# A change to a kernel

A Trainium2 kernel in Tile for eight cores. Each change is traced through the code before it is run; then its result is given, and at the end why.

## The inputs

From the reference program:

~~~python
D_MODEL = 2048
BATCH = 1
SEQ = 512
DEPTH = 1
HEAD_DIM = 128
BLOCK = 128
EPS = 1e-6
A_PATTERNS = ((128, 1), (512, 4), (2048, 16))
A_GROUPS = 3
A_HEADS_PER_GROUP = 4
A_HEADS = A_GROUPS * A_HEADS_PER_GROUP
A_OUT = A_HEADS_PER_GROUP * HEAD_DIM
B_Q_HEADS = 8
B_KV_HEADS = 2
B_WINDOW = 128
B_OUT = B_Q_HEADS * HEAD_DIM
C_HEADS = 4
C_OUT = C_HEADS * 2 * HEAD_DIM
N_MEM = 256
M_HEADS = 4
M_OUT = M_HEADS * HEAD_DIM
N_BRANCH = 4
BRANCH_WIDTHS = (A_OUT, B_OUT, C_OUT, M_OUT)
BRANCH_TOTAL = A_OUT + B_OUT + C_OUT + M_OUT
QK_A_Q, QK_A_K, QK_B_Q, QK_B_K, QK_C_Q, QK_C_K, QK_M_Q, QK_M_K = 0, 1, 2, 3, 4, 5, 6, 7
N_QK_NORMS = 8
N_LAMBDA_VECS = 4
D_IN = sum(IN_SIZES)
kernel_name = "hybrid_dilated_swa_diff_memory_gated"
_drawn_inputs = setup_float32
def setup_float32(seed: int = 0) -> dict:
    key = jax.random.key(0)
    ks = jax.random.split(key, 13)
    f = jnp.float32
    nrm = jax.random.normal
    x = nrm(ks[0], (BATCH, SEQ, D_MODEL), f)
    mem = nrm(ks[1], (BATCH, N_MEM, D_MODEL), f)
    norm_g = 1.0 + 0.02 * nrm(ks[2], (DEPTH, D_MODEL), f)
    w_in = nrm(ks[3], (DEPTH, D_MODEL, D_IN), f) * (D_MODEL ** -0.5)
    b_gate = 0.1 * nrm(ks[4], (DEPTH, N_BRANCH, D_MODEL), f)
    qk_gain = 1.0 + 0.02 * nrm(ks[5], (DEPTH, N_QK_NORMS, HEAD_DIM), f)
    sinks = 0.5 * nrm(ks[6], (DEPTH, B_Q_HEADS), f)
    lam = 0.1 * nrm(ks[7], (DEPTH, N_LAMBDA_VECS, HEAD_DIM), f)
    subln_g = 1.0 + 0.02 * nrm(ks[8], (DEPTH, 2 * HEAD_DIM), f)
    mem_norm_g = 1.0 + 0.02 * nrm(ks[9], (DEPTH, D_MODEL), f)
    w_mem_kv = nrm(ks[10], (DEPTH, D_MODEL, 2 * M_HEADS * HEAD_DIM), f) * (D_MODEL ** -0.5)
    row_scale = jnp.concatenate([jnp.full((w,), w ** -0.5, f) for w in BRANCH_WIDTHS])
    w_branch = nrm(ks[11], (DEPTH, BRANCH_TOTAL, D_MODEL), f) * row_scale[None, :, None]
    w_out = nrm(ks[12], (DEPTH, D_MODEL, D_MODEL), f) * (D_MODEL ** -0.5)
    return {"x": x, "mem": mem, "norm_g": norm_g, "w_in": w_in, "b_gate": b_gate,
            "qk_gain": qk_gain, "sinks": sinks, "lam": lam, "subln_g": subln_g,
            "mem_norm_g": mem_norm_g, "w_mem_kv": w_mem_kv, "w_branch": w_branch, "w_out": w_out}
def setup_float32(seed=0):
    import zlib
    import numpy as np
    out = dict(_drawn_inputs(seed))
    spreads = {}
    factors = {'norm_g': 5.199,
     'b_gate': 5.198,
     'qk_gain': 7.945,
     'sinks': 5.99,
     'subln_g': 8.0,
     'mem_norm_g': 8.0}
    for name, (base, spread) in spreads.items():
        noise = np.random.default_rng([zlib.crc32(name.encode()), seed]).standard_normal(out[name].shape)
        drawn = base * np.exp(spread * noise) if base else spread * noise
        out[name] = __import__('jax').numpy.asarray(drawn.astype(out[name].dtype))
    for name, factor in factors.items():
        out[name] = (out[name] * factor).astype(out[name].dtype)
    return out
def setup_inputs():
    return {k: jnp.asarray(v).astype(jnp.bfloat16) for k, v in setup_float32(0).items()}
~~~

## The kernel

This version passes the check below.

~~~python
import numpy as np
import concourse.bass as bass
from concourse import mybir
from concourse.libnrt import (
    PhysicalAddress,
    get_dma_mask_from_physical,
    logical_to_physical_core_id,
)
BF = mybir.dt.bfloat16
F16 = mybir.dt.float16
F32 = mybir.dt.float32
A = mybir.AluOpType
AF = mybir.ActivationFunctionType
AX = mybir.AxisListType
GROUPS = [list(range(8))]
D = 2048
KT = 16
EPS = 1e-6
SCALE = 128.0**-0.5
LAM_INIT = 0.2
NEG = -1e30
BIG = 3e38
OFF_AQ, OFF_AK, OFF_AV = 0, 1536, 3072
OFF_BQ, OFF_BK, OFF_BV = 4608, 5632, 5888
OFF_CQ, OFF_CK, OFF_CV = 6144, 7168, 8192
OFF_MQ = 9216
OFF_ZA, OFF_ZB, OFF_ZC, OFF_ZM = 9728, 10240, 11264, 12288
OFF_G = 12800
def input_shard_spec():
    return {}
def _tables():
    out = np.zeros((2, 128, 3072), np.float32)
    q = np.arange(128)
    for s in range(2):
        delta = 1 - 2 * s
        def seg(j, keys, own, lo):
            base = 2 * (keys[None, :] - j[:, None])
            dist = -(base + (0 if own else delta))
            return np.where((dist >= 0) & (dist <= lo), base, NEG)
        parts = []
        for lim in (1 << 20, 127):
            parts += [seg(q, np.arange(128), True, lim), seg(q, np.arange(128), False, lim)]
            parts += [seg(128 + q, np.arange(256), True, lim), seg(128 + q, np.arange(256), False, lim)]
        for u in range(2):
            parts += [seg(2 * q + u, np.arange(256), True, 128), seg(2 * q + u, np.arange(256), False, 128)]
            d4 = 4 * (q[None, :] - q[:, None])
            parts.append(np.where(d4 <= 0, d4, NEG))
            parts.append(np.where((d4 <= 0) & (d4 % 16 == 0), d4, NEG))
        out[s] = np.concatenate(parts, axis=1)
    return out
def _core_vec():
    out = np.zeros((8, 8), np.float32)
    for c in range(8):
        p, s = c // 2, c % 2
        sl = [2.0 ** (-2 * (p + 1)), 2.0 ** -(2 * p + 1), 2.0 ** -(2 * p + 2)]
        out[c, 0:3] = sl
        out[c, 3:6] = [(1 - 2 * s) * v for v in sl]
    return out
def kernel(tc, ins, outs):
    import ml_dtypes
    from contextlib import ExitStack
    nc = tc.nc
    out_d = outs[0][0]
    pid = nc.partition_id()
    p = pid // 2
    s = pid % 2
    w_in = ins["w_in"][0].rearrange("(k q) c -> q k c", q=128)
    w_mem = ins["w_mem_kv"][0].rearrange("(k q) c -> q k c", q=128)
    w_br = ins["w_branch"][0].rearrange("(k q) c -> q k c", q=128)
    w_o = ins["w_out"][0].rearrange("(k q) c -> q k c", q=128)
    x_par = ins["x"][0].rearrange("(j two) d -> two j d", two=2)
    mem = ins["mem"][0]
    tab_d = nc.inline_tensor(_tables().astype(ml_dtypes.bfloat16), name="dist_tab")
    cv_d = nc.inline_tensor(_core_vec(), name="core_vec")
    with ExitStack() as st:
        cp = st.enter_context(tc.sbuf_pool(name="cp", bufs=1))
        wp = st.enter_context(tc.sbuf_pool(name="wp", bufs=1))
        tp = st.enter_context(tc.sbuf_pool(name="tp", bufs=1))
        pp = st.enter_context(tc.psum_pool(name="pp", bufs=1))
        def ps_proj(name="pj"):
            return pp.tile([128, 512], F32, name=name, tag="pj", bufs=3)
        def ps_ss(name="ss"):
            return pp.tile([128, 512], F32, name=name, tag="ss", bufs=1)
        def ps_sc(name="sc"):
            return pp.tile([128, 512], F32, name=name, tag="sc", bufs=2)
        def ps_t(name="pt", dtype=F16):
            return pp.tile([128, 8, 128], dtype, name=name, tag="pt", bufs=1)
        def ps_o(name="po"):
            return pp.tile([128, 256], F32, name=name, tag="po", bufs=1)
        xr = [tp.tile([128, D], BF, name=f"xr{b}", tag="xr", bufs=2) for b in range(2)]
        for b, lo, hi in ((0, 0, 1024), (0, 1024, 2048), (1, 0, 2048)):
            nc.sync.dma_start(
                out=xr[b][:, lo:hi],
                in_=x_par[bass.ds(s, 1), b * 128 : b * 128 + 128, lo:hi].rearrange("o j d -> (o j) d"),
            )
        nc.scalar.preload_act_table_set("natural_log_exp_and_others")
        vrow = cp.tile([48, 128], BF, name="vrow")
        nc.sync.dma_start(out=vrow[0:16, :], in_=ins["norm_g"][0].rearrange("(k q) -> k q", q=128))
        nc.sync.dma_start(out=vrow[16:32, :], in_=ins["mem_norm_g"][0].rearrange("(k q) -> k q", q=128))
        nc.sync.dma_start(out=vrow[32:40, :], in_=ins["qk_gain"][0])
        for dt in range(2):
            nc.sync.dma_start(
                out=vrow[40 + 4 * dt : 44 + 4 * dt, :], in_=ins["b_gate"][0][:, bass.ds(pid * 256 + dt * 128, 128)]
            )
        queue = []
        def stream(out, in_, depth=2):
            ins_ = nc.sync.dma_start(out=out, in_=in_).ins
            if len(queue) >= depth:
                tc.add_manual_dep(
                    ins_,
                    queue[-depth],
                    mybir.DependencyInfo(mybir.DependencyClass.Sync, mybir.DependencyReason.DATA),
                    reason="queue depth",
                )
            queue.append(ins_.name)
        def wload(name, parts):
            t = wp.tile([128, KT, 256], BF, name=name, tag="w", bufs=6)
            c = 0
            for src, off, n in parts:
                stream(t[:, :, c : c + n], src[:, :, bass.ds(off, n)])
                c += n
            return t
        wcv = wload("wcv", [(w_in, OFF_CV + p * 256, 256)])
        wck = wload("wck", [(w_in, OFF_CK + p * 256, 256)])
        wcq = wload("wcq", [(w_in, OFF_CQ + p * 256, 256)])
        cv = cp.tile([128, 8], F32, name="cv")
        nc.sync.dma_start(out=cv[:], in_=cv_d[bass.ds(pid, 1), :].to_broadcast([128, 8]))
        wbq = wload("wbq", [(w_in, OFF_BQ + p * 256, 256)])
        wg = {}
        wg[2] = wload("wg2", [(w_in, OFF_G + 2 * D + pid * 256, 256)])
        raw = tp.tile([128, 3072], BF, name="raw", tag="raw")
        stream(raw[:], tab_d[bass.ds(s, 1), :, :].rearrange("o q f -> (o q) f"))
        lamr = tp.tile([128, 512], BF, name="lamr", tag="yo", bufs=2)
        nc.sync.dma_start(
            out=lamr[:], in_=ins["lam"][0:1, :, :].rearrange("o a b -> o (a b)").to_broadcast([128, 512])
        )
        snk16 = cp.tile([128, 2], BF, name="snk16")
        nc.sync.dma_start(out=snk16[:], in_=ins["sinks"][0:1, bass.ds(p * 2, 2)].to_broadcast([128, 2]))
        sub16 = cp.tile([128, 256], BF, name="sub16")
        nc.sync.dma_start(out=sub16[:], in_=ins["subln_g"][0:1, :].to_broadcast([128, 256]))
        wbkv = wload("wbkv", [(w_in, OFF_BK + (p // 2) * 128, 128), (w_in, OFF_BV + (p // 2) * 128, 128)])
        from concourse.masks import make_identity
        id16 = cp.tile([128, 128], F16, name="id16")
        idb = cp.tile([128, 128], BF, name="idb")
        make_identity(nc, id16[:])
        make_identity(nc, idb[:])
        ones = cp.tile([128, 128], BF, name="ones")
        nc.vector.memset(ones[:], 1.0 / 128)
        wsrc = tp.tile([128, 512], BF, name="wsrc", tag="sq", bufs=2)
        nc.vector.memset(wsrc[:], 1.0)
        wps = ps_sc("wps")
        for n in range(13):
            nc.tensor.matmul(wps[:], ones[:], wsrc[:], start=n == 0, stop=n == 12)
        epst = cp.tile([128, 1], F32, name="epst")
        nc.vector.memset(epst[:], EPS)
        hall = cp.tile([128, 2, KT, 256], F16, name="hall")
        cm = cp.tile([128, 1024], F16, name="cm")
        co = cp.tile([128, 1024], F16, name="co")
        bm = cp.tile([128, 256], F16, name="bm")
        bkv = cp.tile([128, 4, 256], F16, name="bkv")
        mm = cp.tile([128, 256], F16, name="mm")
        mo = cp.tile([128, 256], F16, name="mo")
        am_x = cp.tile([128, 512], F16, name="am_x")
        ao = cp.tile([128, 512], F16, name="ao")
        rc = wp.tile([128, 8, 512], BF, name="rc")
        rb = wp.tile([128, 8, 512], BF, name="rb")
        ra = wp.tile([128, 8, 512], BF, name="ra")
        coll = ExitStack()
        cc = coll.enter_context(
            tc.collective(
                replica_groups=GROUPS,
                shared_outs=[hall[:, 1, :, :], co[:], bkv[:], mo[:], ao[:], rc[:], rb[:], ra[:]],
                sems=8,
            )
        )
        sems = list(cc.sems)
        def pair_swap(cc, recv, dst, src, ns):
            n = None
            for arm in tc.SwitchCoreId([mybir.EngineType.Pool], n=256):
                ph = int(arm) % 128
                to = logical_to_physical_core_id(arm.logical ^ 1, arm.node_id_4, trn_type="TRN2")
                pa = PhysicalAddress.from_phys(to)
                mask = get_dma_mask_from_physical(ph, to)
                n = bin(mask).count("1") if n is None else n
                assert n == bin(mask).count("1")
                cc.remote_dma(dst, src, remote_sem=recv, pid=pa.pnc, routing_id=pa.rid, dma_engine_mask=mask)
            cc.wait_inc(recv, n, acquire=[dst], expected_ns=ns)
        def quad_gather(cc, recv, dst, src, ns):
            for arm in tc.SwitchCoreId([mybir.EngineType.Pool], n=256):
                c = arm.logical % 4
                total = 0
                for d in range(4):
                    to = logical_to_physical_core_id(arm.logical - c + d, arm.node_id_4, trn_type="TRN2")
                    pa = PhysicalAddress.from_phys(to)
                    cc.remote_dma(
                        dst[:, 2 * ((c ^ d) & 1) + c // 2, :], src, remote_sem=recv, pid=pa.pnc, routing_id=pa.rid,
                        dma_engine_mask=get_dma_mask_from_physical(int(arm) % 128, to),
                    )
                    total += bin(get_dma_mask_from_physical(to, int(arm) % 128)).count("1")
                cc.wait_inc(recv, total, acquire=[dst], expected_ns=ns)
        def all_gather(cc, recv, dst, src, pat="R q f -> S q R f"):
            inc = cc.remote_dma_broadcast_einops(dst, src, remote_sem=recv, repeat=pat)
            cc.wait_inc(recv, inc, acquire=[dst])
        vt = cp.tile([128, 48], F32, name="vt")
        vq = cp.tile([128, 8], F32, name="vq")
        bg = cp.tile([128, 8], F32, name="bg")
        def behind(ins_, first):
            tc.add_manual_dep(
                ins_.ins,
                first.ins.name,
                mybir.DependencyInfo(mybir.DependencyClass.NoSync, mybir.DependencyReason.DATA),
                reason="issue order",
            )
        def row_rstd(src, act_only=False):
            ssq = cp.tile([128, 2], F32, name="ssq", bufs=3)
            h = tp.tile([128, D], F16, name="h", tag="h", bufs=2)
            r = cp.tile([128, 1], F32, name="r", bufs=3)
            first = None
            if act_only:
                first = nc.scalar.activation(h[:], src[:], AF.Square, accum_out=r[:])
            else:
                nc.scalar.activation(h[:, 1024:2048], src[:, 1024:2048], AF.Square, accum_out=ssq[:, 0:1])
                nc.vector.tensor_tensor_reduce(
                    h[:, 0:1024], src[:, 0:1024], src[:, 0:1024], 1.0, 0.0, A.mult, A.add, ssq[:, 1:2]
                )
                nc.vector.tensor_tensor(r[:], ssq[:, 0:1], ssq[:, 1:2], A.add)
            nc.scalar.activation(r[:], r[:], AF.Ln, bias=epst[:], scale=1.0 / D)
            last = nc.scalar.activation(r[:], r[:], AF.Exp, scale=-0.5)
            return r, h, first, last
        def norm_transpose(src, rh, goff, put, after=None):
            r, h, _, last = rh
            for half in range(2):
                cols = slice(half * 1024, half * 1024 + 1024)
                one = nc.vector.tensor_scalar(h[:, cols], src[:, cols], r[:], None, A.mult)
                if after is not None:
                    behind(one, after)
            for half in range(2):
                pt = pp.tile([128, 8, 128], F16, name="xt", tag="pj", bufs=3)
                for k in range(8):
                    kk = half * 8 + k
                    nc.tensor.transpose(pt[:, k, :], h[:, kk * 128 : kk * 128 + 128], id16[:])
                nv = 5
                g0 = goff + half * 8
                dst = put(half)
                evac = nc.vector.tensor_tensor(
                    dst[:, 0:nv, :],
                    pt[:, 0:nv, :],
                    vt[:, g0 : g0 + nv].unsqueeze(2).to_broadcast([128, nv, 128]),
                    A.mult,
                )
                for k in range(nv, 8):
                    nc.scalar.activation(dst[:, k, :], pt[:, k, :], AF.Copy, scale=vt[:, g0 + k : g0 + k + 1])
            return evac
        rx = [row_rstd(xr[0]), row_rstd(xr[1], act_only=True)]
        behind(rx[1][2], rx[0][3])
        vps = ps_t("vps", BF)
        nc.tensor.transpose(vps[:, 0, 0:48], vrow[:], idb[0:48, 0:48])
        nc.vector.tensor_copy(vt[:], vps[:, 0, 0:48])
        hown = hall[:, 0, :, :]
        evac = norm_transpose(xr[0], rx[0], 0, lambda half: hall[:, 0, half * 8 : half * 8 + 8, 0:128])
        psv = ps_proj("v0")
        korder = [0, 1, 2, 3, 4, 8, 9, 10, 11, 12, 5, 6, 7, 13, 14, 15]
        for n, k in enumerate(korder):
            nc.tensor.matmul(psv[:, 0:256], hown[:, k, 0:128], wcv[:, k, :], start=n == 0, stop=n == KT - 1)
        nc.scalar.copy(cm[:, 512:768], psv[:, 0:256])
        norm_transpose(xr[1], rx[1], 0, lambda half: hall[:, 0, half * 8 : half * 8 + 8, 128:256], after=evac)
        pair_swap(cc, sems[1], hall[:, 1, :, :], hall[:, 0, :, :], 5000)
        nc.vector.tensor_scalar(vq[:], vt[:, 32:40], SCALE, None, A.mult)
        nc.vector.tensor_scalar(bg[:], vt[:, 40:48], -1.0, None, A.mult)
        tabs = cp.tile([128, 3840], F32, name="tabs")
        def build_tab(dst, src, n_own, n_oth, which):
            nc.vector.tensor_scalar(tabs[:, dst : dst + n_own], raw[:, src : src + n_own], cv[:, which : which + 1], None, A.mult)
            nc.vector.tensor_scalar(
                tabs[:, dst + n_own : dst + n_own + n_oth],
                raw[:, src + n_own : src + n_own + n_oth],
                cv[:, which : which + 1],
                cv[:, 3 + which : 4 + which],
                A.mult,
                A.add,
            )
        TC, TB, TA = 0, 768, 768 * 3
        def build_tabs_c():
            build_tab(TC, 0, 128, 128, 0)
            build_tab(TC + 256, 256, 256, 256, 0)
        def build_tabs_b():
            for i in range(2):
                build_tab(TB + 768 * i, 768, 128, 128, 1 + i)
                build_tab(TB + 768 * i + 256, 1024, 256, 256, 1 + i)
        def build_tabs_a():
            for u in range(2):
                build_tab(TA + 768 * u, 1536 + 768 * u, 256, 256, 0)
                nc.vector.tensor_scalar(
                    tabs[:, TA + 768 * u + 512 : TA + 768 * u + 768],
                    raw[:, 1536 + 768 * u + 512 : 1536 + 768 * u + 768],
                    cv[:, 0:1],
                    None,
                    A.mult,
                )
        snk = cp.tile([128, 2], F32, name="snk")
        nsnk = cp.tile([128, 2], F32, name="nsnk")
        nlam = cp.tile([128, 1], F32, name="nlam")
        subg = cp.tile([128, 256], F32, name="subg")
        def build_small():
            nc.vector.tensor_copy(snk[:], snk16[:])
            nc.vector.tensor_scalar(nsnk[:], snk16[:], -1.0, None, A.mult)
            nc.vector.tensor_scalar(subg[:], sub16[:], 1.0 - LAM_INIT, None, A.mult)
            dots = cp.tile([128, 2], F32, name="dots")
            for i in range(2):
                lj = tp.tile([128, 128], F32, name="lj", tag="sq", bufs=2)
                nc.vector.tensor_tensor_reduce(
                    lj[:], lamr[:, 256 * i : 256 * i + 128], lamr[:, 256 * i + 128 : 256 * i + 256],
                    1.0, 0.0, A.mult, A.add, dots[:, i : i + 1],
                )
            ed = cp.tile([128, 2], F32, name="ed")
            nc.scalar.activation(ed[:], dots[:], AF.Exp)
            nc.vector.scalar_tensor_tensor(nlam[:], ed[:, 1:2], -LAM_INIT, ed[:, 0:1], A.add, A.subtract)
        pending = []
        def flush():
            while pending:
                pending.pop(0)()
        def proj_t(pairs, n=256, act=None):
            act = hown if act is None else act
            ps = ps_proj()
            for i, (w, c) in enumerate(pairs):
                for k in range(KT):
                    nc.tensor.matmul(
                        ps[:, i * n : i * n + n], w[:, k, c : c + 128], act[:, k, :], start=k == 0, stop=k == KT - 1
                    )
                if i == 0:
                    flush()
            return ps
        def qk_norm(ps, n, gain, dst, then=None):
            sq = tp.tile([128, 512], BF, name="sq", bufs=2)
            nc.scalar.activation(sq[:, 0:n], ps[:, 0:n], AF.Square)
            def rest():
                ss = ps_ss()
                nc.tensor.matmul(ss[:, 0:n], ones[:], sq[:, 0:n], start=True, stop=True)
                rs = tp.tile([128, 512], F32, name="rs", bufs=2)
                nc.scalar.activation(rs[:, 0:n], ss[:, 0:n], AF.Ln, bias=epst[:])
                nc.scalar.activation(rs[:, 0:n], rs[:, 0:n], AF.Exp, scale=-0.5)
                nc.vector.scalar_tensor_tensor(dst, ps[:, 0:n], gain, rs[:, 0:n], A.mult, A.mult)
                if then is not None:
                    then()
            pending.append(rest)
        def proj_v(ps_ap, w, c, n, tok):
            for k in range(KT):
                nc.tensor.matmul(ps_ap, hown[:, k, tok], w[:, k, c : c + n], start=k == 0, stop=k == KT - 1)
            flush()
        LO, HI = slice(0, 128), slice(128, 256)
        U = [bass.DynSlice(0, 128, 2), bass.DynSlice(1, 128, 2)]
        def sigmoid(dst, ps_ap, n, bias=0.0):
            th = tp.tile([128, 512], F32, name="th", tag="rs", bufs=2)
            nc.scalar.activation(th[:, 0:n], ps_ap, AF.Exp, bias=bias, scale=-1.0)
            nc.scalar.activation(th[:, 0:n], th[:, 0:n], AF.Ln, bias=1.0)
            for d, lo, hi in dst:
                nc.scalar.activation(d, th[:, lo:hi], AF.Exp, scale=-1.0)
        def silu(dst, ps_ap, n):
            sigmoid([(dst, 0, n)], ps_ap, n)
            nc.vector.tensor_tensor(dst, dst, ps_ap, A.mult)
        gate = tp.tile([128, 4, 2, 2, 256], F16, name="gate", tag="raw")
        hflat = hall[:].rearrange("q o k t -> q k o t")
        def gates(i, dts=(0, 1)):
            for dt in dts:
                ps = ps_proj()
                for k in range(KT):
                    nc.tensor.matmul(
                        ps[:], wg[i][:, k, dt * 128 : dt * 128 + 128], hflat[:, k, :, :], start=k == 0, stop=k == KT - 1
                    )
                flush()
                sigmoid(
                    [
                        (
                            gate[:, i, dt, bass.ds(s if o == 0 else 1 - s, 1), :].rearrange("q o t -> q (o t)"),
                            o * 256,
                            o * 256 + 256,
                        )
                        for o in range(2)
                    ],
                    ps[:],
                    512,
                    bg[:, dt * 4 + i : dt * 4 + i + 1],
                )
        def scores(ps_ap, q_ap, k_ap):
            nc.tensor.matmul(ps_ap, q_ap, k_ap, start=True, stop=True)
        def small(name):
            return cp.tile([128, 1], F32, name=name, bufs=4)
        def transpose_p(pr, nch, name):
            pt = ps_t("pt")
            for c in range(nch):
                nc.tensor.transpose(pt[:, c, :], pr[:, c * 128 : c * 128 + 128], id16[:])
            pts = tp.tile([128, 6, 128], F16, name=name, tag="pts", bufs=2)
            nc.vector.tensor_copy(pts[:, 0:nch, :], pt[:, 0:nch, :])
            return pts
        def finish(y, nf, send, f0, tok):
            pt = ps_t("yt", BF)
            for c in range(nf):
                nc.tensor.transpose(pt[:, c, :], y[:, c * 128 : c * 128 + 128], idb[:])
            nc.scalar.copy(send[:, f0 : f0 + nf, tok], pt[:, 0:nf, :])
        qc = cp.tile([128, 512], F16, name="qc")
        ps = ps_proj()
        proj_v(ps[:, 0:256], wcv, 0, 256, HI)
        nc.scalar.copy(cm[:, 768:1024], ps[:, 0:256])
        ps = proj_t([(wck, 0), (wck, 128)])
        qk_norm(ps, 512, vt[:, 37:38], cm[:, 0:512], lambda: pair_swap(cc, sems[0], co[:], cm[:], 3000))
        ps = proj_t([(wcq, 0), (wcq, 128)])
        qk_norm(ps, 512, vq[:, 4:5], qc[:])
        build_small()
        build_tabs_c()
        qb = cp.tile([128, 512], F16, name="qb")
        ps = proj_t([(wbq, 0), (wbq, 128)])
        qk_norm(ps, 512, vq[:, 2:3], qb[:])
        build_tabs_b()
        build_tabs_a()
        gates(2)
        hq = tp.tile([128, KT, 128], F16, name="hq", tag="h", bufs=2)
        nc.vector.tensor_copy(hq[:], hown[:, :, bass.ds((p % 2) * 128, 128)])
        ps = proj_t([(wbkv, 0)], n=128, act=hq)
        for k in range(KT):
            nc.tensor.matmul(ps[:, 128:256], hq[:, k, :], wbkv[:, k, 128:256], start=k == 0, stop=k == KT - 1)
        qk_norm(ps, 128, vt[:, 35:36], bm[:, 0:128], lambda: quad_gather(cc, sems[2], bkv, bm[:], 3000))
        nc.scalar.copy(bm[:, 128:256], ps[:, 128:256])
        wzc = wload("wzc", [(w_in, OFF_ZC + p * 256, 256)])
        wzb = wload("wzb", [(w_in, OFF_ZB + p * 256, 256)])
        sendc = cp.tile([128, 2, 256], BF, name="sendc")
        yraw_c = []
        for tt, tok in enumerate((LO, HI)):
            nk = 128 * (tt + 1)
            prs, rds = [], []
            for c in range(2):
                sc = ps_sc()
                q_ap = qc[:, c * 256 + tt * 128 : c * 256 + tt * 128 + 128]
                scores(sc[:, 0:nk], q_ap, cm[:, c * 256 : c * 256 + nk])
                scores(sc[:, nk : 2 * nk], q_ap, co[:, c * 256 : c * 256 + nk])
                tsc = tp.tile([128, 768], F32, name="tsc", bufs=2)
                nm = small("nm")
                t0 = TC + 256 * tt
                nc.vector.tensor_tensor_reduce(
                    tsc[:, 0 : 2 * nk], sc[:, 0 : 2 * nk], tabs[:, t0 : t0 + 2 * nk], -1.0, BIG, A.add, A.min, nm[:]
                )
                pr = tp.tile([128, 768], F16, name="pr", bufs=3)
                den = small("den")
                nc.scalar.activation(pr[:, 0 : 2 * nk], tsc[:, 0 : 2 * nk], AF.Exp, bias=nm[:], scale=-1.0, accum_out=den[:])
                rd = small("rd")
                nc.vector.reciprocal(rd[:], den[:])
                prs.append(pr)
                rds.append(rd)
            lr = small("lr")
            nc.vector.tensor_tensor(lr[:], rds[1][:], nlam[:], A.mult)
            nc.vector.tensor_scalar(prs[1][:, 0 : 2 * nk], prs[1][:, 0 : 2 * nk], lr[:], None, A.mult)
            am = tp.tile([128, 512], F16, name="am", bufs=2)
            nc.vector.scalar_tensor_tensor(
                am[:, 0 : 2 * nk], prs[0][:, 0 : 2 * nk], rds[0][:], prs[1][:, 0 : 2 * nk], A.mult, A.add
            )
            nch = 2 * (tt + 1)
            pts = transpose_p(am, nch, "ptc")
            po = ps_o()
            for c in range(nch):
                src = cm if c < nch // 2 else co
                b = c % (nch // 2)
                nc.tensor.matmul(
                    po[:], pts[:, c, :], src[:, 512 + b * 256 : 768 + b * 256], start=c == 0, stop=c == nch - 1
                )
            sqc = tp.tile([128, 512], BF, name="sqc", tag="sq", bufs=2)
            ssc = small("ssc")
            nc.scalar.activation(sqc[:, 0:256], po[:], AF.Square, accum_out=ssc[:])
            rsc = small("rsc")
            nc.scalar.activation(rsc[:], ssc[:], AF.Ln, bias=epst[:], scale=1.0 / 256)
            nc.scalar.activation(rsc[:], rsc[:], AF.Exp, scale=-0.5)
            yc = tp.tile([128, 256], F32, name="yc", bufs=2)
            nc.vector.scalar_tensor_tensor(yc[:], po[:], rsc[:], subg[:], A.mult, A.mult)
            yraw_c.append(yc)
        wa0 = wload("wa0", [(w_in, OFF_AK + p * 128, 128), (w_in, OFF_AV + p * 128, 128)])
        wg[1] = wload("wg1", [(w_in, OFF_G + 1 * D + pid * 256, 256)])
        yos = []
        for tt, tok in enumerate((LO, HI)):
            ps = ps_proj()
            proj_v(ps[:, 0:256], wzc, 0, 256, tok)
            sz = tp.tile([128, 256], F32, name="sz", tag="szam", bufs=2)
            silu(sz[:], ps[:, 0:256], 256)
            yo = tp.tile([128, 512], BF, name="yo", bufs=2)
            nc.vector.tensor_tensor(yo[:, 0:256], yraw_c[tt][:], sz[:], A.mult)
            yos.append(yo)
        sendb = cp.tile([128, 2, 256], BF, name="sendb")
        szb = []
        for tt, tok in enumerate((LO, HI)):
            ps = ps_proj()
            proj_v(ps[:, 0:256], wzb, 0, 256, tok)
            sz = tp.tile([128, 256], F32, name="szb", tag="yc", bufs=2)
            silu(sz[:], ps[:, 0:256], 256)
            szb.append(sz)
        wa1 = wload("wa1", [(w_in, OFF_AK + 512 + p * 128, 128), (w_in, OFF_AK + 1024 + p * 128, 128)])
        yraw_b = []
        for tt, tok in enumerate((LO, HI)):
            nk = 128 * (tt + 1)
            nch = 2 * (tt + 1)
            yb = tp.tile([128, 256], F32, name="yb", bufs=2)
            for hh in range(2):
                sc = ps_sc()
                q_ap = qb[:, hh * 256 + tt * 128 : hh * 256 + tt * 128 + 128]
                for o in range(2):
                    scores(sc[:, o * nk : o * nk + nk], q_ap, bkv[:, 2 * o : 2 * o + tt + 1, 0:128])
                tsc = tp.tile([128, 768], F32, name="tsc", bufs=2)
                nm = small("nm")
                t0 = TB + 768 * hh + 256 * tt
                nc.vector.tensor_tensor_reduce(
                    tsc[:, 0 : 2 * nk], sc[:, 0 : 2 * nk], tabs[:, t0 : t0 + 2 * nk], -1.0, nsnk[:, hh : hh + 1], A.add, A.min, nm[:]
                )
                pr = tp.tile([128, 768], F16, name="pr", bufs=3)
                den = small("den")
                nc.scalar.activation(pr[:, 0 : 2 * nk], tsc[:, 0 : 2 * nk], AF.Exp, bias=nm[:], scale=-1.0, accum_out=den[:])
                es = small("es")
                nc.scalar.activation(es[:], snk[:, hh : hh + 1], AF.Exp, bias=nm[:])
                rd = small("rd")
                nc.vector.tensor_tensor(rd[:], den[:], es[:], A.add)
                nc.vector.reciprocal(rd[:], rd[:])
                pts = transpose_p(pr, nch, "ptb")
                po = ps_o()
                for c in range(nch):
                    b = c % (nch // 2) + 2 * (c // (nch // 2))
                    nc.tensor.matmul(
                        po[:, 0:128], pts[:, c, :], bkv[:, b, 128:256], start=c == 0, stop=c == nch - 1
                    )
                nc.vector.tensor_scalar(yb[:, hh * 128 : hh * 128 + 128], po[:, 0:128], rd[:], None, A.mult)
            yraw_b.append(yb)
        for tt, tok in enumerate((LO, HI)):
            finish(yos[tt], 2, sendc, 0, tok)
        all_gather(cc, sems[4], rc[:], sendc[:].rearrange("q f t -> q (f t)"))
        wg[0] = wload("wg0", [(w_in, OFF_G + 0 * D + pid * 256, 256)])
        qa = cp.tile([128, 3, 256], F16, name="qa")
        ka = cp.tile([128, 2, 256], F16, name="ka")
        va = cp.tile([128, 2, 256], F16, name="va")
        qm = cp.tile([128, 256], F16, name="qm")
        ps = ps_proj()
        for tt, tok in enumerate((LO, HI)):
            proj_v(ps[:, tt * 128 : tt * 128 + 128], wa0, 128, 128, tok)
        nc.scalar.copy(am_x[:, 256:512], ps[:, 0:256])
        ps = proj_t([(wa0, 0)])
        qk_norm(ps, 256, vt[:, 33:34], am_x[:, 0:256], lambda: pair_swap(cc, sems[6], ao[:], am_x[:], 3000))
        wa2 = wload("wa2", [(w_in, OFF_AQ + p * 128, 128), (w_in, OFF_AQ + 512 + p * 128, 128)])
        for tt, tok in enumerate((LO, HI)):
            yo = tp.tile([128, 256], BF, name="yob", bufs=2)
            nc.vector.tensor_tensor(yo[:], yraw_b[tt][:], szb[tt][:], A.mult)
            finish(yo, 2, sendb, 0, tok)
        all_gather(cc, sems[5], rb[:], sendb[:].rearrange("q f t -> q (f t)"))
        gates(1)
        memr = tp.tile([128, D], BF, name="memr", tag="xr", bufs=2)
        stream(memr[:], mem[bass.ds(s * 128, 128), :])
        wmem = wload("wmem", [(w_mem, p * 128, 128), (w_mem, 512 + p * 128, 128)])
        ps = proj_t([(wa1, 0), (wa1, 128)])
        qk_norm(ps, 512, vt[:, 33:34], ka[:].rearrange("q g t -> q (g t)"))
        wg[3] = wload("wg3", [(w_in, OFF_G + 3 * D + pid * 256, 256)])
        gates(0)
        wa3 = wload("wa3", [(w_in, OFF_AQ + 1024 + p * 128, 128), (w_in, OFF_MQ + p * 128, 128)])
        memT = cp.tile([128, KT, 128], F16, name="memT")
        norm_transpose(memr, row_rstd(memr), 16, lambda half: memT[:, half * 8 : half * 8 + 8, :])
        ps = proj_t([(wa2, 0), (wa2, 128)])
        qk_norm(ps, 512, vq[:, 0:1], qa[:, 0:2, :].rearrange("q g t -> q (g t)"))
        wa4 = wload("wa4", [(w_in, OFF_AV + 512 + p * 128, 128), (w_in, OFF_AV + 1024 + p * 128, 128)])
        ps = proj_t([(wmem, 0)], n=128, act=memT)
        for k in range(KT):
            nc.tensor.matmul(ps[:, 128:256], memT[:, k, :], wmem[:, k, 128:256], start=k == 0, stop=k == KT - 1)
        qk_norm(ps, 128, vt[:, 39:40], mm[:, 0:128], lambda: pair_swap(cc, sems[3], mo[:], mm[:], 3000))
        nc.scalar.copy(mm[:, 128:256], ps[:, 128:256])
        wzam = wload("wzam", [(w_in, OFF_ZA + p * 128, 128), (w_in, OFF_ZM + p * 128, 128)])
        gates(3, (0,))
        wbr = wp.tile([128, 24, 256], BF, name="wbr")
        stream(wbr[:], w_br[:, :, bass.ds(pid * 256, 256)])
        wo = wp.tile([128, KT, 256], BF, name="wo")
        stream(wo[:], w_o[:, :, bass.ds(pid * 256, 256)])
        xres = cp.tile([128, 4, 256], BF, name="xres")
        for t4 in range(4):
            nc.sync.dma_start(
                out=xres[:, t4, :],
                in_=x_par[t4 // 2, (t4 % 2) * 128 : (t4 % 2) * 128 + 128, bass.ds(pid * 256, 256)],
            )
        ps = proj_t([(wa3, 0)])
        qk_norm(ps, 256, vq[:, 0:1], qa[:, 2, :])
        ps = proj_t([(wa3, 128)])
        qk_norm(ps, 256, vq[:, 6:7], qm[:])
        for u in range(2):
            ps = ps_proj()
            proj_v(ps[:, 0:256], wa4, 0, 256, U[u])
            nc.scalar.copy(va[:, u, :], ps[:, 0:256])
        senda = cp.tile([128, 2, 256], BF, name="senda")
        for u in range(2):
            psz = ps_proj()
            proj_v(psz[:, 0:256], wzam, 0, 256, U[u])
            szam = tp.tile([128, 256], F32, name="szam", bufs=2)
            silu(szam[:], psz[:, 0:256], 256)
            yo = tp.tile([128, 512], BF, name="yo", bufs=2)
            sc = ps_sc()
            scores(sc[:, 0:128], qm[:, U[u]], mm[:, 0:128])
            scores(sc[:, 128:256], qm[:, U[u]], mo[:, 0:128])
            nm = small("nm")
            nc.vector.tensor_reduce(nm[:], sc[:, 0:256], AX.X, A.max, negate=True)
            pr = tp.tile([128, 768], F16, name="pr", bufs=3)
            den = small("den")
            nc.scalar.activation(pr[:, 0:256], sc[:, 0:256], AF.Exp, bias=nm[:], accum_out=den[:])
            rd = small("rd")
            nc.vector.reciprocal(rd[:], den[:])
            pts = transpose_p(pr, 2, "ptm")
            po = ps_o()
            nc.tensor.matmul(po[:, 0:128], pts[:, 0, :], mm[:, 128:256], start=True, stop=False)
            nc.tensor.matmul(po[:, 0:128], pts[:, 1, :], mo[:, 128:256], start=False, stop=True)
            nc.vector.scalar_tensor_tensor(yo[:, 128:256], po[:, 0:128], rd[:], szam[:, 128:256], A.mult, A.mult)
            sc = ps_sc()
            scores(sc[:, 0:256], qa[:, 0, U[u]], am_x[:, 0:256])
            scores(sc[:, 256:512], qa[:, 0, U[u]], ao[:, 0:256])
            sc2 = ps_sc()
            scores(sc2[:, 0:128], qa[:, 1, U[u]], ka[:, 0, U[u]])
            scores(sc2[:, 128:256], qa[:, 2, U[u]], ka[:, 1, U[u]])
            tsc = tp.tile([128, 768], F32, name="tsc", bufs=2)
            t0 = TA + 768 * u
            nm1 = small("nm1")
            nc.vector.tensor_tensor_reduce(
                tsc[:, 0:512], sc[:], tabs[:, t0 : t0 + 512], -1.0, BIG, A.add, A.min, nm1[:]
            )
            nm = small("nm")
            nc.vector.tensor_tensor_reduce(
                tsc[:, 512:768], sc2[:, 0:256], tabs[:, t0 + 512 : t0 + 768], -1.0, nm1[:], A.add, A.min, nm[:]
            )
            pr = tp.tile([128, 768], F16, name="pr", bufs=3)
            den = small("den")
            nc.scalar.activation(pr[:], tsc[:], AF.Exp, bias=nm[:], scale=-1.0, accum_out=den[:])
            rd = small("rd")
            nc.vector.reciprocal(rd[:], den[:])
            pts = transpose_p(pr, 6, "pta")
            po = ps_o()
            vs = [am_x[:, 256:384], am_x[:, 384:512], ao[:, 256:384], ao[:, 384:512], va[:, u, 0:128], va[:, u, 128:256]]
            for c in range(6):
                nc.tensor.matmul(po[:, 0:128], pts[:, c, :], vs[c], start=c == 0, stop=c == 5)
            nc.vector.scalar_tensor_tensor(yo[:, 0:128], po[:, 0:128], rd[:], szam[:, 0:128], A.mult, A.mult)
            finish(yo, 2, senda, 0, U[u])
        all_gather(cc, sems[7], ra[:], senda[:].rearrange("q f t -> q (f t)"))
        coll.close()
        gates(3, (1,))
        pieces = [(0, 0, 256), (1, 0, 128), (1, 128, 128)]
        mra = wp.tile([128, 8, 512], BF, name="mra", tag="w", bufs=6)
        mrb = wp.tile([128, 2, 8, 256], BF, name="mrb", tag="w", bufs=6)
        mr = [mra[:], mrb[:, 0], mrb[:, 1]]
        orv = [wp.tile([128, 2, 8, 256], BF, name=f"orv{o}", tag="w", bufs=6) for o in range(2)]
        coll2 = ExitStack()
        c2 = coll2.enter_context(
            tc.collective(
                replica_groups=GROUPS,
                shared_outs=mr + [orv[t // 2][:, t % 2, :, :] for t in range(4)],
                sems=7,
            )
        )
        sems2 = list(c2.sems)
        def e_tiles(i):
            res = []
            for q in range(4):
                if i == 0:
                    res.append((q, ra, q, 0))
                elif i == 3:
                    res.append((20 + q, ra, q, 1))
                else:
                    base, r = (4, rb) if i == 1 else (12, rc)
                    res += [(base + 2 * q, r, q, 0), (base + 2 * q + 1, r, q, 1)]
            return res
        for pc, (o, t0, nt) in enumerate(pieces):
            acc = None
            for n, i in enumerate((2, 1, 0, 3)):
                ps = ps_proj()
                et = e_tiles(i)
                for dt in range(2):
                    for j, (kt, r, q, f) in enumerate(et):
                        nc.tensor.matmul(
                            ps[:, dt * nt : dt * nt + nt],
                            wbr[:, kt, dt * 128 : dt * 128 + 128],
                            r[:, 2 * q + o, f * 256 + t0 : f * 256 + t0 + nt],
                            start=j == 0,
                            stop=j == len(et) - 1,
                        )
                m = tp.tile([128, 2, 256], F32, name="m", tag="rs" if n else "xr", bufs=2)
                nc.vector.tensor_tensor(
                    m[:, :, 0:nt],
                    gate[:, i, :, o, t0 : t0 + nt],
                    ps[:, 0 : 2 * nt].rearrange("q (d t) -> q d t", d=2),
                    A.mult,
                )
                if acc is None:
                    acc = m[:, :, 0:nt]
                elif n < 3:
                    nacc = tp.tile([128, 2, 256], F32, name="nacc", tag="xr", bufs=2)
                    nc.vector.tensor_tensor(nacc[:, :, 0:nt], acc, m[:, :, 0:nt], A.add)
                    acc = nacc[:, :, 0:nt]
                else:
                    mb = tp.tile([128, 2 * nt], BF, name="mb", tag="h", bufs=2)
                    nc.vector.tensor_tensor(mb[:].rearrange("q (d t) -> q d t", d=2), acc, m[:, :, 0:nt], A.add)
            all_gather(c2, sems2[pc], mr[pc], mb[:])
        out_par = out_d.rearrange("(j two) d -> two j d", two=2)
        for t4 in range(4):
            o, b = t4 // 2, t4 % 2
            pc, t0 = (0, b * 128) if o == 0 else (1 + b, 0)
            nt = pieces[pc][2]
            ps = ps_proj()
            for r in range(8):
                for dt in range(2):
                    nc.tensor.matmul(
                        ps[:, 0:256],
                        mr[pc][:, r, dt * nt + t0 : dt * nt + t0 + 128],
                        wo[:, 2 * r + dt, :],
                        start=r == 0 and dt == 0,
                        stop=r == 7 and dt == 1,
                    )
            ob = orv[o][:, b, 0, :]
            nc.vector.tensor_tensor(ob, ps[:, 0:256], xres[:, t4, :], A.add)
            recv = sems2[3 + t4]
            for arm in tc.SwitchCoreId([mybir.EngineType.Pool, mybir.EngineType.SP], n=256):
                rank = arm.logical % 8
                first = arm.logical - rank
                def phys(r):
                    return logical_to_physical_core_id(first + r, arm.node_id_4, trn_type="TRN2")
                to = phys(0)
                pa = PhysicalAddress.from_phys(to)
                if rank:
                    c2.remote_dma(
                        orv[o][:, b, rank, :], ob, remote_sem=recv, pid=pa.pnc, routing_id=pa.rid,
                        dma_engine_mask=get_dma_mask_from_physical(int(arm) % 128, to),
                    )
                else:
                    total = sum(bin(get_dma_mask_from_physical(phys(r), to)).count("1") for r in range(1, 8))
                    c2.wait_inc(recv, total, acquire=[orv[o][:, b, 1:8, :]])
                    nc.sync.dma_start(
                        out=out_par[o, b * 128 : b * 128 + 128, :],
                        in_=orv[o][:, b, :, :].rearrange("q r c -> q (r c)"),
                    )
        coll2.close()
~~~

## The check

Each version is built for the chip and then run in the instruction-level simulator with its race detector on. The run must end, and the outputs must be finite and agree with the reference within bounds. A version can fail by a data race, a semaphore race, a deadlock, NaN or inf, wrong values, a read of memory that it has not written, or a refusal by the build. The simulator fills memory that was never written with NaN and refuses most reads of bytes that still belong to an earlier tile. Tile gives a tile its slot at its first write; tiles of one tag take their slots in the order in which the code first writes them, while other ready work may be reordered; a deadlock over slots is found when the kernel is built. The race detector takes semaphore waits and drains, with what follows from them, as order. Queue order serves between TensorE's matmuls and transposes, except in the row-tile case below; on another engine it does not order a compute instruction's write after an earlier compute instruction's read, whatever the distance. It also counts as data races, when nothing orders them, two engines on one PSUM bank and 32-partition quadrant, reads included; two matmuls from different row tiles of one tiling mode into one bank and quadrant; and two Pool instructions in which different Q7 cores both read or both write the same 16 partitions, the cores being counted from each operand's start partition. A wait on an engine's compute instruction covers its earlier compute instructions. Most reads of SBUF or PSUM bytes last written under another tensor's name are refused, padding included.

## Change 1, to the kernel above

~~~diff
--- before.py
+++ after.py
@@ -158,7 +158,7 @@
         co = cp.tile([128, 1024], F16, name="co")
         bm = cp.tile([128, 256], F16, name="bm")
         bkv = cp.tile([128, 4, 256], F16, name="bkv")
-        mm = cp.tile([128, 256], F16, name="mm")
+        mm_ = cp.tile([128, 256], F16, name="mm")
         mo = cp.tile([128, 256], F16, name="mo")
         am_x = cp.tile([128, 512], F16, name="am_x")
         ao = cp.tile([128, 512], F16, name="ao")
@@ -359,6 +359,20 @@
             nc.vector.tensor_tensor(dst, dst, ps_ap, A.mult)
         gate = tp.tile([128, 4, 2, 2, 256], F16, name="gate", tag="raw")
         hflat = hall[:].rearrange("q o k t -> q k o t")
+        def gate_out(ps, i, dt):
+            sigmoid(
+                [
+                    (
+                        gate[:, i, dt, bass.ds(s if o == 0 else 1 - s, 1), :].rearrange("q o t -> q (o t)"),
+                        o * 256,
+                        o * 256 + 256,
+                    )
+                    for o in range(2)
+                ],
+                ps[:],
+                512,
+                bg[:, dt * 4 + i : dt * 4 + i + 1],
+            )
         def gates(i, dts=(0, 1)):
             for dt in dts:
                 ps = ps_proj()
@@ -367,19 +381,7 @@
                         ps[:], wg[i][:, k, dt * 128 : dt * 128 + 128], hflat[:, k, :, :], start=k == 0, stop=k == KT - 1
                     )
                 flush()
-                sigmoid(
-                    [
-                        (
-                            gate[:, i, dt, bass.ds(s if o == 0 else 1 - s, 1), :].rearrange("q o t -> q (o t)"),
-                            o * 256,
-                            o * 256 + 256,
-                        )
-                        for o in range(2)
-                    ],
-                    ps[:],
-                    512,
-                    bg[:, dt * 4 + i : dt * 4 + i + 1],
-                )
+                gate_out(ps, i, dt)
         def scores(ps_ap, q_ap, k_ap):
             nc.tensor.matmul(ps_ap, q_ap, k_ap, start=True, stop=True)
         def small(name):
@@ -559,10 +561,9 @@
         ps = proj_t([(wmem, 0)], n=128, act=memT)
         for k in range(KT):
             nc.tensor.matmul(ps[:, 128:256], memT[:, k, :], wmem[:, k, 128:256], start=k == 0, stop=k == KT - 1)
-        qk_norm(ps, 128, vt[:, 39:40], mm[:, 0:128], lambda: pair_swap(cc, sems[3], mo[:], mm[:], 3000))
-        nc.scalar.copy(mm[:, 128:256], ps[:, 128:256])
+        qk_norm(ps, 128, vt[:, 39:40], mm_[:, 0:128], lambda: pair_swap(cc, sems[3], mo[:], mm_[:], 3000))
+        nc.scalar.copy(mm_[:, 128:256], ps[:, 128:256])
         wzam = wload("wzam", [(w_in, OFF_ZA + p * 128, 128), (w_in, OFF_ZM + p * 128, 128)])
-        gates(3, (0,))
         wbr = wp.tile([128, 24, 256], BF, name="wbr")
         stream(wbr[:], w_br[:, :, bass.ds(pid * 256, 256)])
         wo = wp.tile([128, KT, 256], BF, name="wo")
@@ -573,67 +574,117 @@
                 out=xres[:, t4, :],
                 in_=x_par[t4 // 2, (t4 % 2) * 128 : (t4 % 2) * 128 + 128, bass.ds(pid * 256, 256)],
             )
-        ps = proj_t([(wa3, 0)])
-        qk_norm(ps, 256, vq[:, 0:1], qa[:, 2, :])
-        ps = proj_t([(wa3, 128)])
-        qk_norm(ps, 256, vq[:, 6:7], qm[:])
-        for u in range(2):
+        gates(3, (0,))
+        order = []
+        def chained(ins_):
+            if order:
+                behind(ins_, order[-1])
+            order[:] = [ins_]
+        def mm(*args, **kw):
+            chained(nc.tensor.matmul(*args, **kw))
+        def tr(*args):
+            chained(nc.tensor.transpose(*args))
+        ps3 = ps_proj()
+        for i in range(2):
+            for k in range(KT):
+                mm(ps3[:, i * 256 : i * 256 + 256], wa3[:, k, i * 128 : i * 128 + 128], hown[:, k, :], start=k == 0, stop=k == KT - 1)
+        flush()
+        sq3 = tp.tile([128, 512], BF, name="sq3", tag="sq", bufs=2)
+        nc.scalar.activation(sq3[:], ps3[:], AF.Square)
+        def av(u):
             ps = ps_proj()
-            proj_v(ps[:, 0:256], wa4, 0, 256, U[u])
+            for k in range(KT):
+                mm(ps[:, 0:256], hown[:, k, U[u]], wa4[:, k, :], start=k == 0, stop=k == KT - 1)
             nc.scalar.copy(va[:, u, :], ps[:, 0:256])
+        av(0)
+        ss3 = ps_ss()
+        mm(ss3[:], ones[:], sq3[:], start=True, stop=True)
+        rs3 = tp.tile([128, 512], F32, name="rs3", tag="rs", bufs=2)
+        nc.scalar.activation(rs3[:], ss3[:], AF.Ln, bias=epst[:])
+        nc.scalar.activation(rs3[:], rs3[:], AF.Exp, scale=-0.5)
+        nc.vector.scalar_tensor_tensor(qa[:, 2, :], ps3[:, 0:256], vq[:, 0:1], rs3[:, 0:256], A.mult, A.mult)
+        nc.vector.scalar_tensor_tensor(qm[:], ps3[:, 256:512], vq[:, 6:7], rs3[:, 256:512], A.mult, A.mult)
+        av(1)
         senda = cp.tile([128, 2, 256], BF, name="senda")
-        for u in range(2):
+        szam, prs, rds, yos = {}, {}, {}, {}
+        def zam(u):
             psz = ps_proj()
-            proj_v(psz[:, 0:256], wzam, 0, 256, U[u])
-            szam = tp.tile([128, 256], F32, name="szam", bufs=2)
-            silu(szam[:], psz[:, 0:256], 256)
-            yo = tp.tile([128, 512], BF, name="yo", bufs=2)
+            for k in range(KT):
+                mm(psz[:, 0:256], hown[:, k, U[u]], wzam[:, k, :], start=k == 0, stop=k == KT - 1)
+            szam[u] = tp.tile([128, 256], F32, name="szam", bufs=2)
+            silu(szam[u][:], psz[:, 0:256], 256)
+        def softmax_am(u):
             sc = ps_sc()
-            scores(sc[:, 0:128], qm[:, U[u]], mm[:, 0:128])
-            scores(sc[:, 128:256], qm[:, U[u]], mo[:, 0:128])
-            nm = small("nm")
-            nc.vector.tensor_reduce(nm[:], sc[:, 0:256], AX.X, A.max, negate=True)
-            pr = tp.tile([128, 768], F16, name="pr", bufs=3)
-            den = small("den")
-            nc.scalar.activation(pr[:, 0:256], sc[:, 0:256], AF.Exp, bias=nm[:], accum_out=den[:])
-            rd = small("rd")
-            nc.vector.reciprocal(rd[:], den[:])
-            pts = transpose_p(pr, 2, "ptm")
-            po = ps_o()
-            nc.tensor.matmul(po[:, 0:128], pts[:, 0, :], mm[:, 128:256], start=True, stop=False)
-            nc.tensor.matmul(po[:, 0:128], pts[:, 1, :], mo[:, 128:256], start=False, stop=True)
-            nc.vector.scalar_tensor_tensor(yo[:, 128:256], po[:, 0:128], rd[:], szam[:, 128:256], A.mult, A.mult)
-            sc = ps_sc()
-            scores(sc[:, 0:256], qa[:, 0, U[u]], am_x[:, 0:256])
-            scores(sc[:, 256:512], qa[:, 0, U[u]], ao[:, 0:256])
+            mm(sc[:, 0:256], qa[:, 0, U[u]], am_x[:, 0:256], start=True, stop=True)
+            mm(sc[:, 256:512], qa[:, 0, U[u]], ao[:, 0:256], start=True, stop=True)
             sc2 = ps_sc()
-            scores(sc2[:, 0:128], qa[:, 1, U[u]], ka[:, 0, U[u]])
-            scores(sc2[:, 128:256], qa[:, 2, U[u]], ka[:, 1, U[u]])
+            mm(sc2[:, 0:128], qa[:, 1, U[u]], ka[:, 0, U[u]], start=True, stop=True)
+            mm(sc2[:, 128:256], qa[:, 2, U[u]], ka[:, 1, U[u]], start=True, stop=True)
+            mm(sc2[:, 256:384], qm[:, U[u]], mm_[:, 0:128], start=True, stop=True)
+            mm(sc2[:, 384:512], qm[:, U[u]], mo[:, 0:128], start=True, stop=True)
             tsc = tp.tile([128, 768], F32, name="tsc", bufs=2)
             t0 = TA + 768 * u
-            nm1 = small("nm1")
+            nm1, nm, nmm = small("nm1"), small("nm"), small("nmm")
             nc.vector.tensor_tensor_reduce(
                 tsc[:, 0:512], sc[:], tabs[:, t0 : t0 + 512], -1.0, BIG, A.add, A.min, nm1[:]
             )
-            nm = small("nm")
             nc.vector.tensor_tensor_reduce(
                 tsc[:, 512:768], sc2[:, 0:256], tabs[:, t0 + 512 : t0 + 768], -1.0, nm1[:], A.add, A.min, nm[:]
             )
-            pr = tp.tile([128, 768], F16, name="pr", bufs=3)
-            den = small("den")
-            nc.scalar.activation(pr[:], tsc[:], AF.Exp, bias=nm[:], scale=-1.0, accum_out=den[:])
-            rd = small("rd")
+            nc.vector.tensor_reduce(nmm[:], sc2[:, 256:512], AX.X, A.max, negate=True)
+            pr = tp.tile([128, 1024], F16, name="pram", tag="xr", bufs=2)
+            den, rd = cp.tile([128, 2], F32, name="den2", bufs=2), cp.tile([128, 2], F32, name="rd2", bufs=2)
+            nc.scalar.activation(pr[:, 0:768], tsc[:], AF.Exp, bias=nm[:], scale=-1.0, accum_out=den[:, 0:1])
+            nc.scalar.activation(pr[:, 768:1024], sc2[:, 256:512], AF.Exp, bias=nmm[:], accum_out=den[:, 1:2])
             nc.vector.reciprocal(rd[:], den[:])
-            pts = transpose_p(pr, 6, "pta")
+            prs[u], rds[u] = pr, rd
+        def transpose_am(u):
+            pt = ps_t("pt")
+            for c in range(8):
+                tr(pt[:, c, :], prs[u][:, c * 128 : c * 128 + 128], id16[:])
+            pts = tp.tile([128, 8, 128], F16, name="ptam", tag="h", bufs=2)
+            nc.vector.tensor_copy(pts[:, 0:4, :], pt[:, 0:4, :])
+            nc.scalar.copy(pts[:, 4:8, :], pt[:, 4:8, :])
+            prs[u] = pts
+        def values_am(u):
             po = ps_o()
             vs = [am_x[:, 256:384], am_x[:, 384:512], ao[:, 256:384], ao[:, 384:512], va[:, u, 0:128], va[:, u, 128:256]]
             for c in range(6):
-                nc.tensor.matmul(po[:, 0:128], pts[:, c, :], vs[c], start=c == 0, stop=c == 5)
-            nc.vector.scalar_tensor_tensor(yo[:, 0:128], po[:, 0:128], rd[:], szam[:, 0:128], A.mult, A.mult)
-            finish(yo, 2, senda, 0, U[u])
+                mm(po[:, 0:128], prs[u][:, c, :], vs[c], start=c == 0, stop=c == 5)
+            mm(po[:, 128:256], prs[u][:, 6, :], mm_[:, 128:256], start=True, stop=False)
+            mm(po[:, 128:256], prs[u][:, 7, :], mo[:, 128:256], start=False, stop=True)
+            yo = tp.tile([128, 512], BF, name="yo", bufs=2)
+            for i in range(2):
+                f = slice(i * 128, i * 128 + 128)
+                nc.vector.scalar_tensor_tensor(yo[:, f], po[:, f], rds[u][:, i : i + 1], szam[u][:, f], A.mult, A.mult)
+            yos[u] = yo
+        def send_am(u):
+            pt = ps_t("yt", BF)
+            for c in range(2):
+                tr(pt[:, c, :], yos[u][:, c * 128 : c * 128 + 128], idb[:])
+            nc.scalar.copy(senda[:, 0:2, U[u]], pt[:, 0:2, :])
+        psg = {}
+        def last_gate(k0, k1):
+            if k0 == 0:
+                psg[0] = ps_proj()
+            for k in range(k0, k1):
+                mm(psg[0][:], wg[3][:, k, 128:256], hflat[:, k, :, :], start=k == 0, stop=k == KT - 1)
+        zam(0)
+        softmax_am(0)
+        zam(1)
+        transpose_am(0)
+        softmax_am(1)
+        last_gate(0, 7)
+        values_am(0)
+        transpose_am(1)
+        last_gate(7, 13)
+        send_am(0)
+        values_am(1)
+        last_gate(13, 16)
+        send_am(1)
         all_gather(cc, sems[7], ra[:], senda[:].rearrange("q f t -> q (f t)"))
         coll.close()
-        gates(3, (1,))
+        gate_out(psg[0], 3, 1)
         pieces = [(0, 0, 256), (1, 0, 128), (1, 128, 128)]
         mra = wp.tile([128, 8, 512], BF, name="mra", tag="w", bufs=6)
         mrb = wp.tile([128, 2, 8, 256], BF, name="mrb", tag="w", bufs=6)
~~~

### Trace

1. The hunks in order.
 - Tile `mm` is bound to the Python name `mm_`; its tile name stays "mm".
 - The sigmoid call of `gates` moves into `gate_out(ps, i, dt)`.
 - `gates` calls `gate_out`.
 - The memory projection uses `mm_`. `gates(3, (0,))` moves below the `wbr`, `wo` and `xres` loads.
 - The tail is rewritten. Chained PE helpers `mm` and `tr` appear, `wa3` gets one 512-wide norm, and both attentions share `sc2`, `pram` (tag "xr"), `ptam` (tag "h"), `den2`, `rd2` and one `po`. The last gate is split 7/6/3 over `psg[0]`, before `coll.close()`, and its sigmoid runs after.

2. Could a reader of the old name `mm` now meet the function? `mm` is a local bound by `def mm` late in `kernel`. The earlier users are the `qk_norm` destination, the lambda `pair_swap(cc, sems[3], mo[:], mm_[:], 3000)` and the `nc.scalar.copy`; all three say `mm_`. The scores and values say `mm_[:, 0:128]` and `mm_[:, 128:256]`. `shared_outs` lists `mo`, not `mm`. The name is clean.

3. `gate_out`: its index list, 512 width and bias column `dt * 4 + i` equal the old text. `gate_out(psg[0], 3, 1)` writes `gate[:, 3, 1, ...]` with bias `bg[:, 7:8]`, as `gates(3, (1,))` did.

4. Moved `gates(3, (0,))`: is the memory norm still flushed before `mo` is read? `pending` holds one `rest` when the 16 matmuls end, and `flush()` runs the norm and the swap on `sems[3]`. The following `flush()` after `ps3` finds an empty list. The swap's Pool order against `sems[6]` before and `sems[7]` after is unchanged. The loads now ahead of it sit on the SP queue and need no gate result, so nothing waits in a circle.

5. Joint norm. `ps3[:, 0:256]` takes `wa3` columns 0:128, `ps3[:, 256:512]` columns 128:256, both over 256 tokens. The second half's `start` clears the bits of the whole bank. Does that harm the first half? The Trainium skill (PSUM) says only bits are cleared, not data, and the first half has already run k=15. Its sum stays. `sq3` is 512 BF columns, all written; `ss3[:]` is one 2 KiB bank. `qa[:, 2, :]` uses `vq[:, 0:1]` and `rs3[:, 0:256]`; `qm` uses `vq[:, 6:7]` and the upper half. Gains and columns match the removed lines.

6. PE chain. `behind` adds a NoSync edge from each PE instruction to the one before in code, so edges only point backwards. Does slot allocation contradict that order?
 - "pj", 3 slots: `ps3`, `av(0)`, `av(1)`, `psz0`, `psz1`, `psg`. `psz0`, `psz1` and `psg` take slots as they come free: `ps3` gives its slot up after the two DVE products, which come before `psz0`, and the `av` tiles give up theirs after their copies. The next `ps_proj` after `psg` is in the pieces loop.
 - "sc", 2 slots: u=0 takes both. u=1 needs the u=0 reductions and the memory Exp; none needs a later PE instruction.
 - "pt", 1 slot: transpose 0, transpose 1, send 0, send 1. Each is evacuated by copies that need nothing later on PE.
 - "po", 1 slot: `values_am(1)` waits for both products of `yo` 0, which read `rds[0]` and `szam[0]`, ready by then.
 No cycle is left.

7. SBUF tags.
 - "xr" (4096 B, 2 slots): `memr` is done before `pram` 0 and 1 of 2048 B each; `m` and `nacc` follow once the transposes have read them.
 - "h" (4096 B): `hq` and the `memr` `h` are done, then `ptam` 0 and 1 of 2048 B, then `mb` after `values_am`.
 - "szam": two tiles, both held across the stages, 2 slots. "yo": two tiles, 2 slots; the earlier branch-C tiles were already transposed by `finish`.
 - "rs": `rs3`, two `th`, then the `th` of `gate_out`, in code order.
 - "w": `wg3` is released after `last_gate(13, 16)`, ahead of `mra`.

8. Does the space still fit? By the printed shapes, small tiles padded to 32 B: cp holds 61120 B of old tiles plus `nmm` 4×32, `den2` 2×32 and `rd2` 2×32, giving 61376. wp is 49152 + 24576 + 12288 + 8192 = 94208. tp is 55808. The sum is 211392 B. The Trainium skill (SBUF) gives about 208 KiB usable, 212992 B, so 1600 B remain.

9. PSUM conflicts. In `transpose_am`, DVE reads `pt[:, 0:4, :]` and ScalarE `pt[:, 4:8, :]` of one bank (8×128×2 = 2048 B). The skill page on PSUM counts reads against reads as collisions. Nothing in the dataflow orders them, but Tile tracks bank overlap within a tensor and serializes two engines on one bank, so it inserts the wait. In `sc2`, DVE reads 0:256 and then 256:512 into `nmm`; ScalarE's Exp takes `bias=nmm[:]`, so it waits for that reduction, and that wait covers the DVE reads before it. `psg[0]` is alone in its bank while its accumulation is open, so interleaved `start` flags elsewhere do not clear its bits.

10. `po` accumulates 0:128 in six matmuls, then opens 128:256 with `start=True`. The first group is complete, so the cleared bits do not matter, and the second group has two matmuls, the latter adding. DVE reads after both.

11. Values, u=0 and u=1. `pram` columns 0:768 hold the dilated exponentials with `scale=-1.0` and bias `nm`; 768:1024 hold exp(score − max), since `nmm` is negated. Together they fill all 1024 columns before eight transposes read them. Chunks 0..5 meet `vs[0..5]`, 6 meets `mm_`, 7 meets `mo`, in key order. `den` columns 0 and 1 are both written before the reciprocal; `rds[u][:, i:i+1]` and `szam[u][:, f]` pair za with i=0 and zm with i=1. `senda[:, 0:2, U[u]]` is the destination `finish` used.

12. Last gate: k runs 0..6, 7..12, 13..15, with `start` only at k=0 and `stop` at k=15: 16 terms. `hall[:, 1]` is read inside the open collective, as `gates(2)` reads it. `wg[3]` columns 128:256 are dt=1.

13. Operand legality: each DVE instruction has one PSUM tensor at most beside SBUF ones. Transposes write F16 from F16, and BF from BF in `send_am`. `.ins` on the result of a transpose is not shown elsewhere; the printed lines do not settle it, though a matmul-like return is the plain reading.

14. Weighing: no fault was found. The riskiest new access is the pair of reads of `pt` by DVE and ScalarE, closed by Tile's same-bank serialization; next come the chained PE order, closed by the slot walk of step 6, and the 1600 B of room. The version is expected to pass.

Verdict before the run: it passes the check (chance of passing: 86 in 100).

### Result

The version passed the check.

## Why change 1 passed

A near version was refused by the build:

~~~text
ValueError: Not enough space for pool "tp" with 62.5 kb per partition, max_allocated=0 in MemoryType.SB. There was 55.90625 kb per partition left
Pool allocated at kernel.py:100
~~~

From that version to this one:

~~~diff
--- before.py
+++ after.py
@@ -633,5 +633,5 @@
             )
             nc.vector.tensor_reduce(nmm[:], sc2[:, 256:512], AX.X, A.max, negate=True)
-            pr = tp.tile([128, 1024], F16, name="pram", bufs=2)
+            pr = tp.tile([128, 1024], F16, name="pram", tag="xr", bufs=2)
             den, rd = cp.tile([128, 2], F32, name="den2", bufs=2), cp.tile([128, 2], F32, name="rd2", bufs=2)
             nc.scalar.activation(pr[:, 0:768], tsc[:], AF.Exp, bias=nm[:], scale=-1.0, accum_out=den[:, 0:1])
@@ -643,5 +643,5 @@
             for c in range(8):
                 tr(pt[:, c, :], prs[u][:, c * 128 : c * 128 + 128], id16[:])
-            pts = tp.tile([128, 8, 128], F16, name="ptam", bufs=2)
+            pts = tp.tile([128, 8, 128], F16, name="ptam", tag="h", bufs=2)
             nc.vector.tensor_copy(pts[:, 0:4, :], pt[:, 0:4, :])
             nc.scalar.copy(pts[:, 4:8, :], pt[:, 4:8, :])
~~~

The tightest place is SBUF space. `pr = tp.tile([128, 1024], F16, name="pram", tag="xr", bufs=2)` and `pts = tp.tile([128, 8, 128], F16, name="ptam", tag="h", bufs=2)` each need 2048 B per partition. Both borrow slots of 4096 B that `memr` (tag "xr") and `hq` and `h` (tag "h") already pay for. Tiles of one tag share `bufs` slots sized to the largest tile, so the two add nothing to pool "tp".

The near version left the tags out, and each tile became a tag of its own: 2 × 2 × 2048 = 8192 B. Its message gives 62.5 kb needed (64000 B) against 55.90625 kb left (57248 B), 6752 B too much. Without the 8192 B the pool needs 55808 B and 1440 B stay free. The limit comes from the message; the sharing rule is Tile's.

Sharing brings a slot wait, and it closes. The earlier holders have their last readers before `softmax_am(0)` and `transpose_am(0)` in the code, and the later holders (`m`, `nacc`, `mb`) are first written after the tail. The chain made by `behind` only points backwards, and by the slot walks of steps 6 and 7 no slot waits for later PE work.

The two engines reading halves of `pt` share one bank; Tile serializes two engines' same-bank accesses within a tensor. On a chip: not run.

The trace in hindsight. The forecast was right. Step 8 decided it, with step 7's slot walk. Its pools recount: 61376 + 94208 + 55808 = 211392 B.

Step 8 is false at "so 1600 B remain": by the message 57248 − 55808 = 1440 B remain. It took 212992 B from the skill page's "about 208 KiB"; the message with the recounted pools implies 212832 B, 160 B less, and the printed lines do not say where those went.

Step 14 ranked the `pt` reads above the space; the near version's refusal shows space was the closer limit.

Step 13 guessed that a transpose result has `.ins`; the pass settles that in the build. The pass also settles the slot cycle of step 6 and, for the detector, the bank sharing of step 9.

To carry over. When a rewrite adds tiles to a nearly full pool, add up the pool in bytes with each new tag counted as slots times its largest tile; where a tile borrows an existing tag, check that its size fits the slot and that the earlier holders are finished with it.
